# A change to a kernel

A Trainium2 kernel in raw Bass. Each change is traced through the code before it is run; then its result is given, and at the end why.

## The inputs

From the reference program:

~~~python
D_MODEL = 1024
BATCH = 1
SEQ = 512
DEPTH = 2
N_META = 16
MIX_WIDTH = D_MODEL
POOL_WIDTH = MIX_WIDTH // 2
POOL_GROUPS = 4
POOL_GROUP_DIM = POOL_WIDTH // POOL_GROUPS
POOL_WINDOWS = (2, 4, 8, 16)
GLA_WIDTH = MIX_WIDTH - POOL_WIDTH
GLA_HEADS = 4
GLA_KEY_WIDTH = GLA_WIDTH // 2
GLA_DK = GLA_KEY_WIDTH // GLA_HEADS
GLA_DV = GLA_WIDTH // GLA_HEADS
GLA_GATE_RANK = 16
GLA_GATE_TEMP = 16.0
GLA_CHUNK = 64
GLA_PAD = GLA_CHUNK - N_META
D_FF = 2816
IN_PROJ_COLS = POOL_WIDTH + 2 * GLA_KEY_WIDTH + 2 * GLA_WIDTH + GLA_GATE_RANK
DEEPNORM_ALPHA = (2.0 * DEPTH) ** 0.25
DEEPNORM_BETA = (8.0 * DEPTH) ** -0.25
LN_EPS = 1e-5
RMS_EPS = 1e-6
kernel_name = "hymba_pool_gla_macaron_deepnorm"
_drawn_inputs = setup_inputs
def setup_inputs(seed: int = 0) -> dict:
    key = jax.random.key(seed)
    ks = jax.random.split(key, 24)
    f32 = jnp.float32
    def nrm(k, shape, scale):
        return jax.random.normal(k, shape, f32) * scale
    L = DEPTH
    return {
        "x": nrm(ks[0], (BATCH, SEQ, D_MODEL), 1.0),
        "meta_tokens": nrm(ks[1], (N_META, D_MODEL), 1.0),
        "ffn1_w_gate": nrm(ks[2], (L, D_MODEL, D_FF), D_MODEL ** -0.5),
        "ffn1_w_up": nrm(ks[3], (L, D_MODEL, D_FF), D_MODEL ** -0.5),
        "ffn1_w_down": nrm(ks[4], (L, D_FF, D_MODEL), DEEPNORM_BETA * D_FF ** -0.5),
        "ln1_g": 1.0 + nrm(ks[5], (L, D_MODEL), 0.02),
        "ln1_b": nrm(ks[6], (L, D_MODEL), 0.02),
        "w_in": nrm(ks[7], (L, D_MODEL, IN_PROJ_COLS), D_MODEL ** -0.5),
        "w_gate_up": nrm(ks[8], (L, GLA_GATE_RANK, GLA_KEY_WIDTH), GLA_GATE_RANK ** -0.5),
        "b_gate": nrm(ks[9], (L, GLA_KEY_WIDTH), 0.1),
        "w_pool": nrm(ks[10], (L, POOL_GROUPS, POOL_GROUP_DIM, POOL_GROUP_DIM), POOL_GROUP_DIM ** -0.5),
        "pool_scale": 1.0 + nrm(ks[11], (L, POOL_WIDTH), 0.1),
        "gla_norm_g": 1.0 + nrm(ks[12], (L, GLA_WIDTH), 0.02),
        "w_out": nrm(ks[13], (L, MIX_WIDTH, D_MODEL), DEEPNORM_BETA * MIX_WIDTH ** -0.5),
        "ln2_g": 1.0 + nrm(ks[14], (L, D_MODEL), 0.02),
        "ln2_b": nrm(ks[15], (L, D_MODEL), 0.02),
        "ffn2_w_gate": nrm(ks[16], (L, D_MODEL, D_FF), D_MODEL ** -0.5),
        "ffn2_w_up": nrm(ks[17], (L, D_MODEL, D_FF), D_MODEL ** -0.5),
        "ffn2_w_down": nrm(ks[18], (L, D_FF, D_MODEL), DEEPNORM_BETA * D_FF ** -0.5),
        "ln3_g": 1.0 + nrm(ks[19], (L, D_MODEL), 0.02),
        "ln3_b": nrm(ks[20], (L, D_MODEL), 0.02),
    }
def setup_inputs(seed=0):
    import zlib
    import numpy as np
    out = dict(_drawn_inputs(seed))
    spreads = {}
    factors = {'b_gate': 6.077, 'gla_norm_g': 8.0}
    for name, (base, spread) in spreads.items():
        noise = np.random.default_rng([zlib.crc32(name.encode()), seed]).standard_normal(out[name].shape)
        drawn = base * np.exp(spread * noise) if base else spread * noise
        out[name] = __import__('jax').numpy.asarray(drawn.astype(out[name].dtype))
    for name, factor in factors.items():
        out[name] = (out[name] * factor).astype(out[name].dtype)
    return out
~~~

## The kernel

This version passes the check below. Parts that the changes do not touch are left out, as marked.

~~~python
from contextlib import ExitStack
import concourse.bass as bass
from concourse import mybir
F32 = mybir.dt.float32
F32R = mybir.dt.float32r
I32 = mybir.dt.int32
ALU = mybir.AluOpType
ACT = mybir.ActivationFunctionType
P = 128
D = 1024
SEQ = 512
DEPTH = 2
META = 16
T = SEQ + META
HALF = T // 2
KC = D // P
FF = 2816
MT = FF // P
PHASES = ((0, 8), (8, 8), (16, 6))
POOL_W = 512
GROUPS = 4
KEY_W = 256
HEADS = 4
DK = 64
DV = 128
RANK = 16
GATE_TEMP = 16.0
WINDOWS = (2, 4, 8, 16)
ALPHA = (2.0 * DEPTH) ** 0.25
DVE_CENTERS = 4
QUARTERS = 4
RMS_ROWS = HEADS * QUARTERS
LN_EPS = 1e-5
RMS_EPS = 1e-6
SLOTS = 4
RAWS = 2
TILES = 8
PIECE = TILES * P
CH = 128
NCH = SEQ // CH
TAIL = NCH * CH
LEVELS = (64, 32, 16, 8, 4, 2, 1)
FFN_PIECES = 2 * MT + len(PHASES) * KC
MIX_IN = 16
MIX_OUT = 8
LAYER_PIECES = 2 * FFN_PIECES + MIX_IN + MIX_OUT
IN_TILES = (4, 5, 6, 7, 8, 9, 10, 11, 0, 1, 2, 3, 12, 13, 14, 15)
C_LN = 0
C_BG = 48
C_PS = 50
C_GN = 54
C_WP = 64
C_GU = C_WP + GROUPS * P
C_GL = C_GU + KEY_W
C_ALL = C_GL + KC * RANK
CLASSIC = 4
BAND = 4
BLOCK = BAND * P
FAST = MT - CLASSIC
S_ORDER = (1, 3, 2, 4)
V_ORDER = (3, 1, 2, 4)
GROUPS_ORDER = ([("q", 0), ("q", 1), ("k", 0), ("k", 1)] + [("v", h) for h in range(4)]
# ... lines 63 to 65 left out
def gate_piece(l, f, m):
    phase = max(p for p, (m0, _) in enumerate(PHASES) if m0 <= m)
    return l * LAYER_PIECES + (f * (FFN_PIECES + MIX_IN + MIX_OUT) + 2 * m + KC * phase + 1)
def down_piece(l, f, p, mo):
    return l * LAYER_PIECES + (f * (FFN_PIECES + MIX_IN + MIX_OUT) + 2 * sum(PHASES[p]) + KC * p + mo + 1)
def first_piece(l, f):
    return l * LAYER_PIECES + f * (FFN_PIECES + MIX_IN + MIX_OUT)
def fast_index(l, f, m):
    return (2 * l + f) * FAST + m - CLASSIC
def whole(n):
    r = n % LAYER_PIECES
    if FFN_PIECES <= r < FFN_PIECES + MIX_IN + MIX_OUT:
        return True
    r -= 0 if r < FFN_PIECES else FFN_PIECES + MIX_IN + MIX_OUT
    for p, (m0, nm) in enumerate(PHASES):
        at = 2 * m0 + KC * p
        if at <= r < at + 2 * nm:
            return m0 + (r - at) // 2 < CLASSIC
    return True
def stream_ready(l, idx):
    kind, n = GROUPS_ORDER[idx]
    if kind == "w":
        return "pw_acc", l * 4 + (n + 1)
    if kind in "pg":
        done = 4 * (kind == "g") + n // 2
        if n % 2 == 0:
            return "out_acc", l * 8 + (done + 1)
        return "piece_done", l * LAYER_PIECES + (FFN_PIECES + MIX_IN + done + 1)
    base = {"q": 0, "k": 2, "v": 4, "u": 8, "r": 12}[kind]
    return "piece_done", l * LAYER_PIECES + (FFN_PIECES + base + n + 1)
START_ORDER = (("piece", 0), ("x", 0), ("piece", 1), ("piece", 2), ("x", 1), ("x", 2), ("piece", 3),
               ("x", 3), ("x", 4), ("x", 5), ("x", 6), ("x", 7))
START_LOW_ORDER = (("piece", 0), ("piece", 1), ("piece", 2), ("x", 0), ("x", 1), ("x", 2), ("piece", 3),
                   ("x", 3), ("x", 4), ("x", 5), ("x", 6), ("x", 7))
ALL = (0, HALF, 2)
OWN = (META, SEQ, 1)
def halved(span):
    return (span[0], (T - span[0]) // 2, 2)
def stat_blocks(span):
    return (T // 6, 6) if span == ALL else (SEQ // 4, 4)
def build(nc, x_t, stream, params, out_t):
    ctx = ExitStack()
    with ctx:
        def sb(name, shape, dt=F32, where=ctx):
            return where.enter_context(nc.sbuf_tensor(name, shape, dt))
        def sem(name):
            return ctx.enter_context(nc.semaphore(name))
# ... lines 113 to 115 left out
        X = sb("X", [P, KC, T])
# ... lines 117 to 183 left out
        PS = [ctx.enter_context(nc.psum_tensor(f"PS{i}", [P, 2, 512], F32)) for i in range(4)]
        def pair(i, span=ALL):
            return PS[i][:, 0:span[2], 0:span[1]]
        def rank_weights():
            return par[:, C_GL:C_ALL].rearrange("p (k r) -> p k r", r=RANK)
        def halves(ap, span=ALL):
            return ap[:, span[0]:T].rearrange("p (a b) -> p a b", a=span[2])
        def part(i, span, p):
            return PS[i][:, p, 0:halved(span)[1]]
        def tokens(span, p):
            n = halved(span)[1]
            return slice(span[0] + p * n, span[0] + (p + 1) * n)
        def matmul_parts(ps, span):
            first, n, count = span
            return [(PS[ps][:, i, 0:n], slice(first + i * n, first + (i + 1) * n)) for i in range(count)]
# ... lines 199 to 212 left out
        S = {n: sem(n) for n in names}
# ... lines 214 to 218 left out
        LN_PER = 3
        def wait_piece(eng, n):
            eng.wait_ge(lo_done[n % SLOTS], n // SLOTS + 1)
        def wait_raw(eng, n):
            eng.wait_ge(raw_full[n % RAWS], 16 * ((n - SLOTS) // RAWS + 1))
        def wait_stream(eng, l, idx):
            name, value = stream_ready(l, idx)
            eng.wait_ge(S[name], value)
# ... lines 227 to 243 left out
        def _(pool):
            def split(n):
                slot = n % SLOTS
                pool.wait_ge(S["raw_hi"], n + 1)
                nc.gpsimd.tensor_tensor(w_lo[:, slot, :], raw[:, slot % RAWS, :], w_hi[:, slot, :].bitcast(F32),
                                        ALU.subtract).then_inc(lo_done[slot], 1)
            nc.gpsimd.memset(level_mask[:, :, :], 1).then_inc(S["consts"], 1)
            nc.gpsimd.memset(ident_mask[:, :], 0).then_inc(S["consts"], 1)
# ... lines 252 to 270 left out
            for n in range(SLOTS, DEPTH * LAYER_PIECES):
                if whole(n):
                    split(n)
            pool.wait_ge(S["mean_first_copied"], DEPTH * LN_PER)
            pool.wait_ge(S["mean_copied"], DEPTH * LN_PER)
            for k in range(DVE_CENTERS, KC):
                nc.gpsimd.tensor_tensor(X[:, k, META:T], X[:, k, META:T], mean[:, META:T],
                                        ALU.subtract).then_inc(S["pool_centered"], 1)
        @block.tensor
        def _(pe):
            def tile_products(o, tok, slot, t, k, rhs_hi, rhs_lo, first, last):
                hi = w_hi[:, slot, t * P:(t + 1) * P]
                lo = w_lo[:, slot, t * P:(t + 1) * P]
                nc.tensor.matmul(o, hi, rhs_hi[:, k, tok], start=first, stop=False)
                nc.tensor.matmul(o, hi, rhs_lo[:, k, tok], start=False, stop=False)
                return nc.tensor.matmul(o, lo, rhs_hi[:, k, tok], start=False, stop=last)
# ... lines 287 to 289 left out
                def with_high(j, o, tok):
                    nc.tensor.matmul(o, hi[j], x_hi[:, k, tok], start=k == 0, stop=False)
                    nc.tensor.matmul(o, lo[j], x_hi[:, k, tok], start=False, stop=False)
# ... lines 293 to 314 left out
            def product(ps, slot, rhs_hi, rhs_lo, n, t0=0, span=ALL):
                for k in range(n):
                    for o, tok in matmul_parts(ps, span):
                        m = tile_products(o, tok, slot, t0 + k, k, rhs_hi, rhs_lo, k == 0, k == n - 1)
                return m
            def last_product(ps, slot, rhs_hi, rhs_lo, n, t0, span):
                for p, (o, tok) in enumerate(matmul_parts(ps, halved(span))):
                    for k in range(n):
                        m = tile_products(o, tok, slot, t0 + k, k, rhs_hi, rhs_lo, k == 0, k == n - 1)
                    m.then_inc(S["acc_first" if p == 0 else "piece_done"], 1)
            def fast_product(o, hi, lo, rhs_hi, rhs_lo, start, stop):
                for k in range(BAND):
                    w = slice(k * P, (k + 1) * P)
                    nc.tensor.matmul(o, hi[:, w], rhs_hi[:, k, :], start=start and k == 0, stop=False,
                                     skip_group_check=True)
                    nc.tensor.matmul(o, hi[:, w], rhs_lo[:, k, :], start=False, stop=False, skip_group_check=True)
                    m = nc.tensor.matmul(o, lo[:, w], rhs_hi[:, k, :], start=False, stop=stop and k == BAND - 1,
                                         skip_group_check=True)
                return m
# ... lines 334 to 345 left out
                def mixed(j):
                    return v_hi[:, j - 1, :, 0:n], v_lo[:, j - 1, :, 0:n]
                def summed(j):
                    pe.wait_ge(S["s_lo_done"], 4 * i + j)
                    return s_hi[:, j - 1, :], s_lo[:, j - 1, :]
# ... lines 351 to 364 left out
            def ffn(l, f, span):
                F22, FP, FD = l * 44 + 22 * f, first_piece(l, f), l * 32 + 16 * f
                LN = l * LN_PER + 2 * f
# ... lines 368 to 412 left out
            def ln_stats(LN, span):
                n_tok, blocks = stat_blocks(span)
                def columns(bank, sums, p):
                    for c in range(p * blocks // 2, (p + 1) * blocks // 2):
                        tok = slice(span[0] + c * n_tok, span[0] + (c + 1) * n_tok)
                        m = nc.tensor.matmul(PS[0][0:n_tok, bank, c:c + 1], sums[:, tok], ones_mean[:, 0:1],
                                             start=True, stop=True)
                    return m
                def spread_mean(p):
                    return nc.tensor.matmul(part(1, span, p), ones_mean[:, :], sum_x[:, tokens(span, p)],
                                            start=True, stop=True)
                def spread_rstd(p):
                    return nc.tensor.matmul(part(3, span, p), ones[0:n_tok, :], diag[0:n_tok, tokens(span, p)],
                                            start=True, stop=True)
# ... lines 427 to 432 left out
                columns(1, sum_sq, 0)
                spread_mean(0).then_inc(S["mean_first"], 1)
                pe.wait_ge(S["s1_done"], LN * 7 + 7)
                columns(0, sum_x, 1).then_inc(S["mean_acc"], 1)
                pe.wait_ge(S["s2_done"], LN * 7 + 7)
                columns(1, sum_sq, 1).then_inc(S["msq_acc"], 1)
                pe.wait_ge(S["resid_done"], LN * KC + KC)
                spread_mean(1).then_inc(S["mean_spread"], 1)
                pe.wait_ge(S["diag_first"], LN + 1)
                spread_rstd(0).then_inc(S["rstd_first"], 1)
                pe.wait_ge(S["diag_done"], LN + 1)
                spread_rstd(1).then_inc(S["rstd_spread"], 1)
            def group_free(l, idx):
                kind, n = GROUPS_ORDER[idx]
                at = {"q": ("qkv_evac", 8, n), "k": ("qkv_evac", 8, 2 + n), "v": ("qkv_evac", 8, 4 + n),
                      "u": ("u_evac", 4, n), "w": ("w_evac", 4, n), "r": ("sr_evac", 4, n),
                      "p": ("wop_evac", 8, n)}.get(kind)
                if kind == "g":
                    pe.wait_ge(S["resid_done"], l * 24 + (8 + n + 1))
                else:
                    pe.wait_ge(S[at[0]], l * at[1] + (at[2] + 1))
            def mixer(l, span):
                FP = l * LAYER_PIECES + FFN_PIECES
                LN = l * LN_PER + 1
# ... lines 457 to 467 left out
                def project(idx, span=ALL):
                    wait_piece(pe, FP + pieces[0])
                    group_free(l, idx - 2)
                    product(idx % 2, pieces[0] % 4, x_hi, x_lo, KC, span=span).then_inc(S["piece_done"], 1)
                    pieces[0] += 1
                def pool_product(idx, g):
                    pe.wait_ge(S["pool_done"], l * 4 + (g + 1))
                    group_free(l, idx - 2)
                    for half in range(2):
                        m = nc.tensor.matmul(PS[idx % 2][:, half, 0:HALF], par[:, C_WP + g * P:C_WP + (g + 1) * P],
                                             ft[:, g % 2, half * HALF:(half + 1) * HALF], start=True, stop=True)
                    m.then_inc(S["pw_acc"], 1)
                def gate_logits():
                    pe.wait_ge(S["glr_done"], l + 1)
                    for t in range(2):
                        for half in range(2):
                            m = nc.tensor.matmul(PS[2 + t][:, half, 0:HALF],
                                                 par[0:2 * RANK, C_GU + t * P:C_GU + (t + 1) * P],
                                                 glr[:, half * HALF:(half + 1) * HALF], start=True, stop=True)
                        m.then_inc(S["z_acc"], 1)
                def rows(h):
                    return slice((h % 2) * DK, (h % 2 + 1) * DK)
                def by_row_tiles():
                    return [(2 * hp + odd, c) for hp in range(2) for c in range(NCH) for odd in range(2)]
                def even_tails(product):
                    product(0)
                    product(2).then_inc(S["row_sync"], 1)
                def odd_tails(product):
                    product(1)
                    return product(3)
                def diagonal():
                    pe.wait_ge(S["qkv_evac"], l * 8 + 4)
                    pe.wait_ge(S["zb_done"], l * 2 + 2)
                    for h, c in by_row_tiles():
                        tok = slice(c * CH, (c + 1) * CH)
                        m = nc.tensor.matmul(PS[2 + h % 2][:, h // 2, tok], qk[rows(h), 2 + h // 2, tok],
                                             qk[rows(h), h // 2, tok], start=True, stop=True)
                    m.then_inc(S["diag_acc"], 1)
                def tail_diagonal(h):
                    return nc.tensor.matmul(PS[3][0:META, 0, place(h) * META:(place(h) + 1) * META],
                                            qk[rows(h), 2 + h // 2, TAIL:T], qk[rows(h), h // 2, TAIL:T],
                                            start=True, stop=True)
                def v_transpose(h):
                    pe.wait_ge(S["qkv_evac"], l * 8 + (4 + h + 1))
                    if h > 0:
                        pe.wait_ge(S["v_tok_done"], l * 4 + h)
                        pe.wait_ge(S["v_tail_done"], l * 4 + h)
                    for c in range(NCH):
                        nc.tensor.transpose(PS[3][:, 1, c * CH:(c + 1) * CH], ft[:, h % 2, c * CH:(c + 1) * CH], ident[:, :])
                    nc.tensor.transpose(PS[3][0:META, 0, 256:256 + DV], ft[:, h % 2, TAIL:T],
                                        ident[:, :]).then_inc(S["vtr_acc"], 1)
                def k_transpose(t):
                    pe.wait_ge(S["kdec_done"], l + 1)
                    if t == 0:
                        pe.wait_ge(S["v_tok_done"], l * 4 + 4)
                    else:
                        pe.wait_ge(S["kd_tok_done"], l * 2 + 1)
                    for c in range(NCH):
                        m = nc.tensor.transpose(PS[3][:, 1, c * CH:(c + 1) * CH], kdec[:, t, c * CH:(c + 1) * CH], ident[:, :])
                    m.then_inc(S["ktr_acc"], 1)
# ... lines 528 to 537 left out
                    def tail_level(h):
                        return nc.tensor.matmul(PS[3][0:META, 0, place(h) * 8:(place(h) + 1) * 8],
                                                kt[rows(h), i % 2, h // 2, TAIL:T], qt[rows(h), i % 2, h // 2, 256:264],
                                                start=True, stop=True)
# ... lines 542 to 551 left out
                def chunk_updates(t):
                    pe.wait_ge(S["kd_tok_done"], l * 2 + 2)
                    if t == 1:
                        pe.wait_ge(S["s_done"], l * 2 + 1)
                    pe.wait_ge(S["consts_dve"], 1)
                    for h in (2 * t, 2 * t + 1):
                        for c in range(NCH):
                            m = nc.tensor.matmul(PS[3][rows(h), 1, c * DV:(c + 1) * DV], kd_tok[:, t, c, rows(h)],
                                                 v_tok[:, h, c, :], start=True, stop=True)
                    m.then_inc(S["u_acc"], 1)
# ... lines 562 to 579 left out
                def mean_squares():
                    pe.wait_ge(S["osq_done"], l * 4 + 4)
                    pe.wait_ge(S["o_done"], l * 4 + 4)
                    for h in range(HEADS):
                        for q in range(QUARTERS):
                            row = h * QUARTERS + q
                            tok = slice(first + q * n_quarter, first + (q + 1) * n_quarter)
                            m = nc.tensor.matmul(PS[2][0:RMS_ROWS, 0, 0:n_quarter],
                                                 rms_comb[:, RMS_ROWS - 1 - row:2 * RMS_ROWS - 1 - row],
                                                 ex[:, h, tok], start=row == 0, stop=row == RMS_ROWS - 1)
                    m.then_inc(S["ms_acc"], 1)
                def spread_rms(h):
                    pe.wait_ge(S["masks"], 1)
                    pe.wait_ge(S["rms_inv"], l + 1)
                    if h >= 2:
                        pe.wait_ge(S["o_scaled"], l * 4 + (h - 1))
                    for q in range(QUARTERS):
                        row = h * QUARTERS + q
                        bank, at = divmod(q * n_quarter, span[1])
                        m = nc.tensor.matmul(PS[2 + h % 2][:, bank, at:at + n_quarter],
                                             ident[0:RMS_ROWS, row:row + 1].to_broadcast([RMS_ROWS, P]),
                                             rms_rows[:, 0:n_quarter], start=True, stop=True)
                    m.then_inc(S["rms_spread"], 1)
                def out_product(idx, mo, part, rhs_hi, rhs_lo):
                    piece = MIX_IN + part * 4 + mo // 2
                    if mo % 2 == 0:
                        wait_piece(pe, FP + piece)
                    group_free(l, idx - 2)
                    if part == 1 and mo == KC - 1:
                        last_product(idx % 2, piece % 4, rhs_hi, rhs_lo, 4, 4, span)
                        return
                    m = product(idx % 2, piece % 4, rhs_hi, rhs_lo, 4, 4 * (mo % 2), span)
                    m.then_inc(S["out_acc" if mo % 2 == 0 else "piece_done"], 1)
# ... lines 613 to 655 left out
                def pool_part(mo):
                    out_product(20 + mo, mo, 0, yp_hi, yp_lo)
# ... lines 658 to 675 left out
            def layer(l, span):
                ffn(l, 0, ALL)
                ln_stats(l * LN_PER, ALL)
                mixer(l, span)
                ln_stats(l * LN_PER + 1, span)
                ffn(l, 1, span)
                ln_stats(l * LN_PER + 2, span)
# ... lines 683 to 686 left out
        def _(act):
            def silu_of(m, F22, layout):
                nc.scalar.activation(halves(silu, layout), pair(2 * (m % 2), layout), ACT.Silu).then_inc(S["silu_done"], 1)
            def h_high(m, m0, F22, span):
                act.wait_ge(S["prod_done"], F22 + (m + 1))
                nc.scalar.activation(h_hi[:, m - m0, span[0]:T], prod[:, span[0]:T], ACT.Copy).then_inc(S["h_hi_done"], 1)
            def v_high(l, f, j, n):
                act.wait_ge(S["v_sum_done"], 4 * (2 * l + f) + V_ORDER.index(j) + 1)
                nc.scalar.activation(v_hi[:, j - 1, :, 0:n], v_sum[:, j - 1, :, 0:n], ACT.Copy).then_inc(S["v_hi_done"], 1)
            def sum_high(i, j):
                act.wait_ge(S["s_sum_done"], 4 * i + S_ORDER.index(j) + 1)
                if i > 0:
                    act.wait_ge(S[("p5_acc", "p6_acc", "p7_acc", "p3_acc")[j - 1]], i)
                nc.scalar.activation(s_hi[:, j - 1, :], s_sum[:, j - 1, :], ACT.Copy).then_inc(S["s_hi_done"], 1)
            def high_part(n, part):
                act.wait_ge(S["piece_done"], n - SLOTS + 1)
                wait_raw(act, n)
                nc.scalar.activation(w_hi[:, n % SLOTS, part], raw[:, n % RAWS, part], ACT.Copy).then_inc(S["raw_hi"], 1)
            def up_high(n):
                high_part(n, slice(BLOCK, 2 * BLOCK))
# ... lines 707 to 778 left out
            def high(l, n):
                if n >= LAYER_PIECES and type(l) is int and l == DEPTH - 1:
                    return
                act.wait_ge(S["piece_done"], l * LAYER_PIECES + (n - SLOTS + 1))
                act.wait_ge(raw_full[n % RAWS], l * (16 * LAYER_PIECES // RAWS) + 16 * ((n - SLOTS) // RAWS + 1))
                nc.scalar.activation(w_hi[:, n % SLOTS, :], raw[:, n % RAWS, :], ACT.Copy).then_inc(S["raw_hi"], 1)
            def squares(l, r, n, per_piece, span):
                LN = l * LN_PER + r
                act.wait_ge(S["consts_dve"], 1)
                nc.scalar.activation(warm[:, 1:2], warm[:, 0:1], ACT.Sqrt).then_inc(S["warm_done"], 1)
                for k in range(KC):
                    if k == KC - 1:
# ... lines 791 to 793 left out
                        nc.scalar.activation(sq[:, k % 2, tok], X[:, k, tok], ACT.Square).then_inc(S["sq_first"], 1)
                        tok = tokens(span, 1)
                    else:
                        tok = slice(span[0], T)
# ... lines 798 to 804 left out
            def norm(l, r, n, span, final=False):
                LN = l * LN_PER + r
                act.wait_ge(S["par_loaded"], l * 16 + 16)
                def copy_mean(p):
                    return nc.scalar.activation(mean[:, tokens(span, p)], part(1, span, p), ACT.Copy)
                act.wait_ge(S["mean_first"], LN + 1)
                copy_mean(0).then_inc(S["mean_first_copied"], 1)
                act.wait_ge(S["var_done"], LN + 1)
                n_tok, blocks = stat_blocks(span)
                nc.scalar.activation(col_std[0:n_tok, 0:blocks], col_var[0:n_tok, 0:blocks], ACT.Sqrt)\
                    .then_inc(S["std_done"], 1)
                act.wait_ge(S["mean_spread"], LN + 1)
                copy_mean(1).then_inc(S["mean_copied"], 1)
                g = C_LN + 16 * r
                def affine(out, k, tok):
                    normed = X[:, k, tok] if final else xhat[:, k % 2, tok]
                    return nc.scalar.activation(out[:, k, tok], normed, ACT.Identity, bias=par[:, g + 8 + k:g + 9 + k],
                                                scale=par[:, g + k:g + k + 1])
                for k in range(KC):
                    tok = slice(span[0], T)
                    if k == 0:
                        act.wait_ge(S["xhat_first"], LN + 1)
                        if not final:
                            affine(x_hi, 0, tokens(span, 0)).then_inc(S["x_hi_first"], 1)
                            tok = tokens(span, 1)
                    act.wait_ge(S["xhat_done"], LN * KC + (k + 1))
                    if not final:
                        affine(x_hi, k, tok).then_inc(S["x_hi_done"], 1)
                    affine(X, k, slice(span[0], T)).then_inc(S["x_full_done"], 1)
                    if k == 0:
                        high(l, n + SLOTS)
            def mixer(l, span):
                def evac(idx, out, scale=1.0):
                    wait_stream(act, l, idx)
                    nc.scalar.activation(halves(out), pair(idx % 2), ACT.Copy, scale=scale).then_inc(S["qkv_evac"], 1)
                def exp_of(i):
                    act.wait_ge(S["arg_done"], l * 8 + (i + 2))
                    e = ex[:, 2 * (i % 2):2 * (i % 2) + 2, :] if LEVELS[i] <= META // 2 else \
                        ex[:, 2 * (i % 2):2 * (i % 2) + 2, 0:SEQ]
                    nc.scalar.activation(e, e, ACT.Exp, scale=1.0 / GATE_TEMP).then_inc(S["exp_done"], 1)
                def v_to_tokens(h):
                    act.wait_ge(S["vtr_acc"], l * 4 + (h + 1))
                    nc.scalar.activation(v_tok[:, h, :, :].rearrange("p c d -> p (c d)"), PS[3][:, 1, :],
                                         ACT.Copy).then_inc(S["v_tok_done"], 1)
                def k_to_tokens(t):
                    act.wait_ge(S["ktr_acc"], l * 2 + (t + 1))
                    nc.scalar.activation(kd_tok[:, t, :, :].rearrange("p c d -> p (c d)"), PS[3][:, 1, :],
                                         ACT.Copy).then_inc(S["kd_tok_done"], 1)
# ... lines 853 to 860 left out
                for t in range(2):
                    act.wait_ge(S["z_acc"], l * 2 + (t + 1))
                    nc.scalar.activation(halves(bcum[:, t, :]), pair(2 + t), ACT.Identity,
                                         bias=par[:, C_BG + t:C_BG + t + 1]).then_inc(S["zb_done"], 1)
                act.wait_ge(S["abs_done"], l + 1)
# ... lines 866 to 900 left out
                for h, idx in enumerate((15, 17, 18, 19)):
                    wait_stream(act, l, idx)
                    nc.scalar.activation(halves(s_r[:, h, :], span), pair(idx % 2, span), ACT.Silu).then_inc(S["sr_evac"], 1)
                    high(l, n0 + 12 + h)
                for h in range(HEADS):
                    act.wait_ge(S["o_done"], l * 4 + (h + 1))
                    nc.scalar.activation(ex[:, h, :], qk[:, h, :], ACT.Square).then_inc(S["osq_done"], 1)
                def o_high(h):
                    act.wait_ge(S["o_fin"], l * 4 + (h + 1))
                    nc.scalar.activation(x_hi[:, h, span[0]:T], qk[:, h, span[0]:T], ACT.Copy).then_inc(S["o_hi_done"], 1)
# ... lines 911 to 938 left out
            def layer(l, span):
                ffn(l, 0, ALL)
                norm(l, 0, FFN_PIECES - 1, ALL)
                mixer(l, span)
                norm(l, 1, FFN_PIECES + MIX_IN + MIX_OUT - 1, span)
                ffn(l, 1, span)
                norm(l, 2, LAYER_PIECES - 1, span, final=span == OWN)
            for l in range(DEPTH - 1):
                layer(l, ALL)
# ... lines 948 to 951 left out
        def _(dve):
            V = nc.vector
            def product_of(m, F22, layout, scale):
                V.scalar_tensor_tensor(out=halves(prod, layout), in0=pair(2 * (m % 2) + 1, layout), scalar=scale,
                                       in1=halves(silu, layout), op0=ALU.mult, op1=ALU.mult).then_inc(S["prod_done"], 1)
            def h_low(m, m0, F22, span):
                dve.wait_ge(S["h_hi_done"], F22 + (m + 1))
                V.tensor_tensor(h_lo[:, m - m0, span[0]:T], prod[:, span[0]:T], h_hi[:, m - m0, span[0]:T].bitcast(F32),
                                ALU.subtract).then_inc(S["h_lo_done"], 1)
            def fast_prod(l, f, m, F22, span):
                dve.wait_ge(S["silu_done"], F22 + (m + 1))
                dve.wait_ge(S["piece_done"], gate_piece(l, f, m) + 1)
                dve.wait_ge(S["c22_done"], fast_index(l, f, m) + 1)
                dve.wait_ge(S["h_lo_done"], F22 + m)
                product_of(m, F22, halved(span), -0.5)
            def v_sums(l, f, span, js):
                n = halved(span)[1]
                early, late = tokens(span, 0), tokens(span, 1)
                b11, b12 = X[:, 0:BAND, early], X[:, 0:BAND, late]
                b21, b22 = X[:, BAND:KC, early], X[:, BAND:KC, late]
                at = 4 * (2 * l + f)
                v = [v_sum[:, j, :, 0:n] for j in range(4)]
                for j in js:
                    if j == 3:
                        x = V.tensor_tensor(v[2], b22, b12, ALU.subtract)
                    elif j == 1:
                        x = V.tensor_tensor(v[0], b11, b12, ALU.subtract)
                    elif j == 2:
                        dve.wait_ge(S["v_sum_done"], at + 1)
                        x = V.scalar_tensor_tensor(out=v[1], in0=v[2], scalar=-1.0, in1=b11, op0=ALU.mult, op1=ALU.subtract)
                    else:
                        dve.wait_ge(S["v_sum_done"], at + 3)
                        x = V.scalar_tensor_tensor(out=v[3], in0=v[1], scalar=-1.0, in1=b21, op0=ALU.mult, op1=ALU.subtract)
                    x.then_inc(S["v_sum_done"], 1)
            def v_low(l, f, span, j):
                n = halved(span)[1]
                dve.wait_ge(S["v_hi_done"], 4 * (2 * l + f) + V_ORDER.index(j) + 1)
                V.tensor_tensor(v_lo[:, j - 1, :, 0:n], v_sum[:, j - 1, :, 0:n], v_hi[:, j - 1, :, 0:n].bitcast(F32),
                                ALU.subtract).then_inc(S["v_lo_done"], 1)
            def w_sums(i, gate, js):
                low, high = slice(0, BLOCK), slice(BLOCK, 2 * BLOCK)
                g, u = raw[:, gate % RAWS, :], raw[:, (gate + 1) % RAWS, :]
                for j in js:
# ... lines 995 to 1008 left out
                    x.then_inc(S["s_sum_done"], 1)
            def raw_low(n, part):
                dve.wait_ge(S["raw_hi"], n + 1)
                V.tensor_tensor(w_lo[:, n % SLOTS, part], raw[:, n % RAWS, part], w_hi[:, n % SLOTS, part].bitcast(F32),
                                ALU.subtract).then_inc(lo_done[n % SLOTS], 1)
            def sum_low(i, j):
                dve.wait_ge(S["s_hi_done"], 4 * i + j)
                V.tensor_tensor(s_lo[:, j - 1, :], s_sum[:, j - 1, :], s_hi[:, j - 1, :].bitcast(F32),
                                ALU.subtract).then_inc(S["s_lo_done"], 1)
            def pair_low(gate):
                raw_low(gate, slice(0, 2 * BLOCK))
                raw_low(gate + 1, slice(BLOCK, 2 * BLOCK))
            def ffn(l, f, span):
                F22, FP = l * 44 + 22 * f, first_piece(l, f)
                n = halved(span)[1]
                piece = 0
                v_sums(l, f, span, (3, 1))
                for p, (m0, nm) in enumerate(PHASES):
# ... lines 1027 to 1079 left out
                    if p == len(PHASES) - 1:
                        if f == 0:
                            dve.wait_ge(S["par_loaded"], l * 16 + 16)
                            dve.wait_ge(S["rank_hi_done"], l + 1)
                            V.tensor_tensor(w_rank[:, :, RANK:2 * RANK], rank_weights(),
                                            w_rank[:, :, 0:RANK].bitcast(F32), ALU.subtract).then_inc(S["rank_lo_done"], 1)
                        resid(l * LN_PER + 2 * f, lambda mo: ("piece_done", down_piece(l, f, p, mo)), 4, span)
                        break
                    i = fast_index(l, f, m0 + nm)
                    nxt = FP + piece + KC
                    for mo in range(KC):
                        dve.wait_ge(S["piece_done"], down_piece(l, f, p, mo))
                        if p == 0:
                            V.scalar_tensor_tensor(out=halves(X[:, mo, :], span), in0=halves(X[:, mo, :], span), scalar=ALPHA,
                                                   in1=pair(mo % 4, span), op0=ALU.mult, op1=ALU.add).then_inc(S["down_evac"], 1)
                        else:
                            dve.wait_ge(S["down_evac"], l * 32 + 16 * f + 8)
                            V.tensor_tensor(halves(X[:, mo, :], span), halves(X[:, mo, :], span), pair(mo % 4, span),
                                            ALU.add).then_inc(S["down_evac"], 1)
                        if mo == 4:
# ... lines 1100 to 1110 left out
            def resid(LN, ready, pairs, span):
                tok = slice(span[0], T)
                def add_square(k):
                    dve.wait_ge(S["sq_done"], LN * KC + (k + 1))
                    if k == 1:
                        V.tensor_tensor(sum_sq[:, tok], sq[:, 0, tok], sq[:, 1, tok], ALU.add).then_inc(S["s2_done"], 1)
                    elif k > 1:
                        dve.wait_ge(S["s2_done"], LN * 7 + (k - 1))
                        V.tensor_tensor(sum_sq[:, tok], sum_sq[:, tok], sq[:, k % 2, tok], ALU.add).then_inc(S["s2_done"], 1)
                for mo in range(KC - 1):
                    name, value = ready(mo)
                    dve.wait_ge(S[name], value)
                    V.tensor_tensor(halves(X[:, mo, :], span), halves(X[:, mo, :], span), pair(mo % pairs, span),
                                    ALU.add).then_inc(S["resid_done"], 1)
                    if mo >= 1:
                        add_square(mo - 1)
                        dve.wait_ge(S["resid_done"], LN * KC + (mo + 1))
                        if mo > 1:
                            dve.wait_ge(S["s1_done"], LN * 7 + (mo - 1))
                        V.tensor_tensor(sum_x[:, tok], X[:, 0, tok] if mo == 1 else sum_x[:, tok], X[:, mo, tok],
                                        ALU.add).then_inc(S["s1_done"], 1)
                add_square(KC - 2)
                k = KC - 1
                dve.wait_ge(S["s1_done"], LN * 7 + 6)
                for p in range(2):
                    h = tokens(span, p)
                    if p == 0:
                        dve.wait_ge(S["acc_first"], LN + 1)
                    else:
                        name, value = ready(k)
                        dve.wait_ge(S[name], value)
                    V.tensor_tensor(X[:, k, h], X[:, k, h], part(k % pairs, span, p), ALU.add)\
                        .then_inc(S["resid_done" if p else "resid_first"], 1)
                    dve.wait_ge(S["resid_done" if p else "resid_first"], LN * KC + KC if p else LN + 1)
                    V.tensor_tensor(sum_x[:, h], sum_x[:, h], X[:, k, h], ALU.add).then_inc(S["s1_done" if p else "s1_first"], 1)
                    dve.wait_ge(S["s2_done"], LN * 7 + 6)
                    dve.wait_ge(S["sq_done" if p else "sq_first"], LN * KC + KC if p else LN + 1)
                    V.tensor_tensor(sum_sq[:, h], sum_sq[:, h], sq[:, k % 2, h], ALU.add)\
                        .then_inc(S["s2_done" if p else "s2_first"], 1)
            def norm(LN, span, final=False):
                n_tok, blocks = stat_blocks(span)
                tok = slice(span[0], T)
                def center(k, h=tok):
                    out = X[:, k, h] if final else xhat[:, k % 2, h]
                    return V.tensor_tensor(out, X[:, k, h], mean[:, h], ALU.subtract)
                def scale_first(p):
                    h = tokens(span, p)
                    x = X[:, 0, h] if final else xhat[:, 0, h]
                    return V.tensor_tensor(x, x, part(3, span, p), ALU.mult)
                def scale(k):
                    x = halves(X[:, k, :] if final else xhat[:, k % 2, :], halved(span))
                    V.tensor_tensor(x, x, pair(3, halved(span)), ALU.mult).then_inc(S["xhat_done"], 1)
                def diagonals(p):
                    n = blocks // 2
                    return V.tensor_tensor(diag[0:n_tok, tokens(span, p)].rearrange("p (c i) -> p c i", i=n_tok),
                                           ident[0:n_tok, 0:n_tok].rearrange("p (o i) -> p o i", o=1)
                                           .to_broadcast([n_tok, n, n_tok]),
                                           col_rstd[0:n_tok, p * n:(p + 1) * n].rearrange("p (c o) -> p c o", o=1)
                                           .to_broadcast([n_tok, n, n_tok]), ALU.mult)
                dve.wait_ge(S["mean_acc"], LN + 1)
                V.tensor_copy(col_mean[0:n_tok, 0:blocks], PS[0][0:n_tok, 0, 0:blocks]).then_inc(S["mean_done"], 1)
                dve.wait_ge(S["mean_done"], LN + 1)
                V.tensor_tensor(col_mean_sq[0:n_tok, 0:blocks], col_mean[0:n_tok, 0:blocks], col_mean[0:n_tok, 0:blocks],
                                ALU.mult).then_inc(S["mean_sq_done"], 1)
                dve.wait_ge(S["mean_sq_done"], LN + 1)
                dve.wait_ge(S["msq_acc"], LN + 1)
                V.scalar_tensor_tensor(out=col_var[0:n_tok, 0:blocks], in0=PS[0][0:n_tok, 1, 0:blocks], scalar=LN_EPS,
                                       in1=col_mean_sq[0:n_tok, 0:blocks], op0=ALU.add, op1=ALU.subtract)\
                    .then_inc(S["var_done"], 1)
                dve.wait_ge(S["mean_first_copied"], LN + 1)
                center(0, tokens(span, 0)).then_inc(S["centered_first"], 1)
                dve.wait_ge(S["std_done"], LN + 1)
                V.reciprocal(col_rstd[0:n_tok, 0:blocks], col_std[0:n_tok, 0:blocks]).then_inc(S["rstd_done"], 1)
                dve.wait_ge(S["masks"], 1)
                dve.wait_ge(S["rstd_done"], LN + 1)
                diagonals(0).then_inc(S["diag_first"], 1)
                diagonals(1).then_inc(S["diag_done"], 1)
                dve.wait_ge(S["mean_copied"], LN + 1)
                center(0, tokens(span, 1)).then_inc(S["centered"], 1)
                if final:
                    for k in range(1, DVE_CENTERS):
                        center(k).then_inc(S["centered"], 1)
                dve.wait_ge(S["rstd_first"], LN + 1)
                dve.wait_ge(S["centered_first"], LN + 1)
                scale_first(0).then_inc(S["xhat_first"], 1)
                dve.wait_ge(S["rstd_spread"], LN + 1)
                dve.wait_ge(S["centered"], LN * KC + 1)
                scale_first(1).then_inc(S["xhat_done"], 1)
                if final:
                    for k in range(1, KC):
                        if k < DVE_CENTERS:
                            dve.wait_ge(S["centered"], LN * KC + (k + 1))
                        else:
                            dve.wait_ge(S["pool_centered"], k - DVE_CENTERS + 1)
                        scale(k)
                    return
                def lo(k):
                    dve.wait_ge(S["x_full_done"], LN * KC + (k + 1))
                    V.tensor_tensor(x_lo[:, k, tok], X[:, k, tok], x_hi[:, k, tok].bitcast(F32),
                                    ALU.subtract).then_inc(S["x_lo_done"], 1)
                center(1).then_inc(S["centered"], 1)
                for k in range(1, KC):
                    dve.wait_ge(S["centered"], LN * KC + (k + 1))
                    scale(k)
                    lo(k - 1)
                    if k < KC - 1:
                        center(k + 1).then_inc(S["centered"], 1)
                lo(KC - 1)
            def mixer(l, span):
                tok = slice(span[0], T)
                pair_exp = [ex[:, 0:2, :], ex[:, 2:4, :]]
                steps = {"pool": 0, "kq": 0, "arg": 0}
                def step(name, total, ins):
                    steps[name] = steps.get(name, 0) + 1
                    ins.then_inc(S[name], 1)
                    dve.wait_ge(S[name], l * total + steps[name])
                dve.wait_ge(S["glr_acc"], l + 1)
                V.tensor_copy(halves(glr[:, :]), PS[2][0:2 * RANK, :, 0:HALF]).then_inc(S["glr_done"], 1)
                V.memset(acc_a[:, :, :, :], 0.0).then_inc(S["acc_zero"], 1)
                dve.wait_ge(S["zb_done"], l * 2 + 2)
                V.scalar_tensor_tensor(out=ex[:, 0:2, :], in0=bcum[:, :, :], scalar=-1.0, in1=bcum[:, :, :],
                                       op0=ALU.mult, op1=ALU.max).then_inc(S["abs_done"], 1)
                dve.wait_ge(S["ln_done"], l + 1)
                step("b_step", 2, V.scalar_tensor_tensor(out=bcum[:, :, :], in0=bcum[:, :, :], scalar=0.0,
                                                         in1=ex[:, 0:2, :], op0=ALU.min, op1=ALU.subtract))
                step("b_step", 2, V.tensor_tensor_scan(bcum[:, 0, :], chunk_mask[:, :], bcum[:, 0, :], 0.0,
                                                       ALU.mult, ALU.add))
# ... lines 1238 to 1240 left out
                def chunks(ap, n=CH, upto=SEQ):
                    return ap[:, :, 0:upto].rearrange("p t (c i) -> p t c i", i=n)
                b4 = chunks(bcum)
                for t in range(2):
                    i = V.tensor_tensor(chunks(pair_exp[1])[:, t], b4[:, t, :, CH - 1:CH].to_broadcast([P, NCH, CH]),
                                        b4[:, t], ALU.subtract)
                    i.then_inc(S["arg_done"] if t == 1 else S["arg_step"], 1)
                dve.wait_ge(S["exp_done"], l * 9 + 1)
# ... lines 1249 to 1251 left out
                def arguments(i):
                    s = LEVELS[i]
                    upto = T if s <= META // 2 else SEQ
                    e = chunks(pair_exp[i % 2], 2 * s, upto)
                    b = chunks(bcum, 2 * s, upto)
                    nb = upto // (2 * s)
                    for t in range(2):
                        ref = b[:, t, :, s - 1:s].to_broadcast([P, nb, s])
                        V.tensor_tensor(e[:, t, :, 0:s], ref, b[:, t, :, 0:s], ALU.subtract).then_inc(S["arg_step"], 1)
                        x = V.tensor_tensor(e[:, t, :, s:2 * s], b[:, t, :, s:2 * s], ref, ALU.subtract)
                        x.then_inc(S["arg_step"] if t == 0 else S["arg_done"], 1)
                def decayed(i):
# ... lines 1264 to 1298 left out
                def v_tail_copy(h):
                    dve.wait_ge(S["vtr_acc"], l * 4 + (h + 1))
                    V.tensor_copy(v_tail[:, h, :], PS[3][0:META, 0, 256:256 + DV]).then_inc(S["v_tail_done"], 1)
                def pool_windows(g, idx):
                    u = ft[:, g % 2, :]
                    wait_stream(dve, l, idx)
                    if g < 2:
                        dve.wait_ge(S["vtr_acc"], l * 4 + (g + 3))
                    V.tensor_copy(halves(u), pair(idx % 2)).then_inc(S["u_evac"], 1)
                    dve.wait_ge(S["u_evac"], l * 4 + (g + 1))
                    src = u
# ... lines 1310 to 1316 left out
                    step("pool_step", 14, V.tensor_tensor(src[:, 0:w], src[:, 0:w], inv_count[:, 0:w], ALU.mult))
                    V.tensor_tensor(u[:, 0:w], src[:, 0:w], u[:, 0:w], ALU.subtract).then_inc(S["arg_step"], 1)
                    V.scalar_tensor_tensor(out=u[:, w:T], in0=src[:, w:T], scalar=1.0 / w, in1=u[:, w:T],
                                           op0=ALU.mult, op1=ALU.subtract).then_inc(S["pool_done"], 1)
                    dve.wait_ge(S["pool_done"], l * 4 + (g + 1))
                def pool_out(g, idx):
                    wait_stream(dve, l, idx)
                    ps_scale = par[:, C_PS + g:C_PS + g + 1]
                    V.tensor_scalar(halves(yp_hi[:, g, :]), pair(idx % 2), ps_scale, None, ALU.mult).then_inc(S["wsplit_step"], 1)
                    V.tensor_scalar(halves(win[:, 0, :]), pair(idx % 2), ps_scale, None, ALU.mult).then_inc(S["wsplit_step"], 1)
                    dve.wait_ge(S["wsplit_step"], l * 8 + (2 * g + 2))
                    V.tensor_tensor(yp_lo[:, g, :], win[:, 0, :], yp_hi[:, g, :].bitcast(F32),
                                    ALU.subtract).then_inc(S["w_evac"], 1)
                    dve.wait_ge(S["masks"], 1)
                    dve.wait_ge(S["w_evac"], l * 4 + (g + 1))
                def states(t):
                    dve.wait_ge(S["u_acc"], l * 2 + (t + 1))
                    step("s_step", 6, V.tensor_copy(state[:, t, 0, :], PS[3][:, 1, 0:DV]))
                    for c in range(1, NCH):
                        x = V.scalar_tensor_tensor(out=state[:, t, c, :], in0=state[:, t, c - 1, :],
                                                   scalar=elast[:, t, c:c + 1], in1=PS[3][:, 1, c * DV:(c + 1) * DV],
                                                   op0=ALU.mult, op1=ALU.add)
                        if c < NCH - 1:
                            step("s_step", 6, x)
                    x.then_inc(S["s_done"], 1)
                def take_o(h):
                    dve.wait_ge(S["o_acc"], l * 4 + (h + 1))
                    V.tensor_copy(qk[:, h, 0:SEQ], PS[2 + h % 2][:, 0, :]).then_inc(S["arg_step"], 1)
                    V.tensor_copy(qk[:, h, TAIL:T], PS[2 + h % 2][:, 1, 0:META]).then_inc(S["o_done"], 1)
                def finish_o(h):
                    dve.wait_ge(S["rms_spread"], l * 4 + (h + 1))
                    V.tensor_tensor(halves(qk[:, h, :], span), halves(qk[:, h, :], span), pair(2 + h % 2, span),
                                    ALU.mult).then_inc(S["o_scaled"], 1)
                    dve.wait_ge(S["o_scaled"], l * 4 + (h + 1))
                    V.scalar_tensor_tensor(out=qk[:, h, tok], in0=qk[:, h, tok], scalar=par[:, C_GN + h:C_GN + h + 1],
                                           in1=s_r[:, h, tok], op0=ALU.mult, op1=ALU.mult).then_inc(S["o_fin"], 1)
                def split_o(h):
                    dve.wait_ge(S["o_hi_done"], l * 4 + (h + 1))
                    V.tensor_tensor(x_lo[:, h, tok], qk[:, h, tok], x_hi[:, h, tok].bitcast(F32),
                                    ALU.subtract).then_inc(S["o_lo_done"], 1)
                def take_pool_part(mo):
                    idx = 20 + mo
                    wait_stream(dve, l, idx)
                    V.scalar_tensor_tensor(out=halves(X[:, mo, :], span), in0=halves(X[:, mo, :], span), scalar=ALPHA,
                                           in1=pair(idx % 2, span), op0=ALU.mult, op1=ALU.add).then_inc(S["wop_evac"], 1)
                dve.wait_ge(S["masks"], 1)
                dve.wait_ge(S["diag_acc"], l + 1)
# ... lines 1364 to 1447 left out
            for kind, n in START_LOW_ORDER:
                if kind == "piece":
                    dve.wait_ge(S["raw_hi"], n + 1)
                    V.tensor_tensor(w_lo[:, n, :], raw_first[:, n, :], w_hi[:, n, :].bitcast(F32),
                                    ALU.subtract).then_inc(lo_done[n], 1)
                else:
                    if n == 0:
                        dve.wait_ge(S["x_hi_first"], 1)
                    dve.wait_ge(S["x_hi_done"], n + 1)
                    V.tensor_tensor(x_lo[:, n, :], X[:, n, :], x_hi[:, n, :].bitcast(F32),
                                    ALU.subtract).then_inc(S["x_lo_done"], 1)
            dve.wait_ge(S["consts_dve"], 1)
            for n in range(SLOTS):
                wait_piece(dve, n)
            def layer(l, span):
                ffn(l, 0, ALL)
                norm(l * LN_PER, ALL)
                mixer(l, span)
                norm(l * LN_PER + 1, span)
                ffn(l, 1, span)
                norm(l * LN_PER + 2, span, final=span == OWN)
            for l in range(DEPTH - 1):
                layer(l, ALL)
            layer(DEPTH - 1, OWN)
def place(h):
    return 2 * (h % 2) + h // 2
def tiles(w):
    k, m = w.shape
    return w.reshape(k // 128, 128, m // 128, 128).transpose(2, 1, 0, 3)
def kernel(x, meta_tokens, ffn1_w_gate, ffn1_w_up, ffn1_w_down, ln1_g, ln1_b, w_in, w_gate_up, b_gate, w_pool,
# ... lines 1478 to 1481 left out
    A = np.asarray
# ... lines 1483 to 1486 left out
    for l in range(DEPTH):
        for f, (wg, wu, wd) in enumerate(((ffn1_w_gate, ffn1_w_up, ffn1_w_down), (ffn2_w_gate, ffn2_w_up, ffn2_w_down))):
# ... lines 1489 to 1496 left out
            if f == 0:
                stream[n:n + MIX_IN] = tiles(A(w_in)[l][:, :16 * P])[list(IN_TILES)]
                n += MIX_IN
                wo = tiles(A(w_out)[l])
                for part in range(2):
                    for mo in range(0, KC, 2):
                        stream[n, :, 0:4] = wo[mo, :, 4 * part:4 * part + 4]
                        stream[n, :, 4:8] = wo[mo + 1, :, 4 * part:4 * part + 4]
                        n += 1
        for r, (g, b) in enumerate(((ln1_g, ln1_b), (ln2_g, ln2_b), (ln3_g, ln3_b))):
# ... lines 1507 to 1517 left out
    aps = [nc.dram_tensor(name, a.shape, F32, kind="ExternalInput").ap() for name, a in arrays.items()]
    out = nc.dram_tensor("out_t", (D, SEQ), F32, kind="ExternalOutput").ap()
# ... lines 1520 to 1523 left out
~~~

## The check

Each version is built for the chip and then run in the instruction-level simulator with its race detector on. The run must end, and the outputs must be finite and agree with the reference within bounds. A version can fail by a data race, a semaphore race, a deadlock, NaN or inf, wrong values, a read of memory that it has not written, or a refusal by the build. The simulator fills memory that was never written with NaN and refuses most reads of bytes that still belong to an earlier tile. The race detector takes semaphore waits and drains, with what follows from them, as order. Queue order serves between TensorE's matmuls and transposes, except in the row-tile case below; on another engine it does not order a compute instruction's write after an earlier compute instruction's read, whatever the distance. It also counts as data races, when nothing orders them, two engines on one PSUM bank and 32-partition quadrant, reads included; two matmuls from different row tiles of one tiling mode into one bank and quadrant; and two Pool instructions in which different Q7 cores both read or both write the same 16 partitions, the cores being counted from each operand's start partition. A wait on an engine's compute instruction covers its earlier compute instructions. Most reads of SBUF or PSUM bytes last written under another tensor's name are refused, padding included.

## Change 1, to the kernel above

~~~diff
--- before.py
+++ after.py
@@ -1153,6 +1153,14 @@
                 def center(k, h=tok):
                     out = X[:, k, h] if final else xhat[:, k % 2, h]
                     return V.tensor_tensor(out, X[:, k, h], mean[:, h], ALU.subtract)
+                def center_first(p):
+                    h = tokens(span, p)
+                    if final:
+                        return V.tensor_tensor(X[:, 0, h], X[:, 0, h], part(1, span, p), ALU.subtract)
+                    return center(0, h)
+                def center_spread(k):
+                    x = halves(X[:, k, :], halved(span))
+                    return V.tensor_tensor(x, x, pair(1, halved(span)), ALU.subtract)
                 def scale_first(p):
                     h = tokens(span, p)
                     x = X[:, 0, h] if final else xhat[:, 0, h]
@@ -1177,19 +1185,19 @@
                 V.scalar_tensor_tensor(out=col_var[0:n_tok, 0:blocks], in0=PS[0][0:n_tok, 1, 0:blocks], scalar=LN_EPS,
                                        in1=col_mean_sq[0:n_tok, 0:blocks], op0=ALU.add, op1=ALU.subtract)\
                     .then_inc(S["var_done"], 1)
-                dve.wait_ge(S["mean_first_copied"], LN + 1)
-                center(0, tokens(span, 0)).then_inc(S["centered_first"], 1)
+                dve.wait_ge(S["mean_first" if final else "mean_first_copied"], LN + 1)
+                center_first(0).then_inc(S["centered_first"], 1)
                 dve.wait_ge(S["std_done"], LN + 1)
                 V.reciprocal(col_rstd[0:n_tok, 0:blocks], col_std[0:n_tok, 0:blocks]).then_inc(S["rstd_done"], 1)
                 dve.wait_ge(S["masks"], 1)
                 dve.wait_ge(S["rstd_done"], LN + 1)
                 diagonals(0).then_inc(S["diag_first"], 1)
                 diagonals(1).then_inc(S["diag_done"], 1)
-                dve.wait_ge(S["mean_copied"], LN + 1)
-                center(0, tokens(span, 1)).then_inc(S["centered"], 1)
+                dve.wait_ge(S["mean_spread" if final else "mean_copied"], LN + 1)
+                center_first(1).then_inc(S["centered"], 1)
                 if final:
                     for k in range(1, DVE_CENTERS):
-                        center(k).then_inc(S["centered"], 1)
+                        center_spread(k).then_inc(S["centered"], 1)
                 dve.wait_ge(S["rstd_first"], LN + 1)
                 dve.wait_ge(S["centered_first"], LN + 1)
                 scale_first(0).then_inc(S["xhat_first"], 1)
~~~

### Trace

1. The hunks, in the diff's order.
 - Hunk 1, in the DVE `norm`, adds `center_first(p)`. With `final` it does `X[:, 0, h] - part(1, span, p)`, reading PS[1] bank p; otherwise it calls `center(0, h)`.
 - Hunk 1 also adds `center_spread(k)`, which subtracts `pair(1, halved(span))` (PS[1], banks 0 and 1) from X[:, k] in place.
 - Hunk 2a makes the DVE's first wait `mean_first` instead of `mean_first_copied` when `final`, and calls `center_first(0)`.
 - Hunk 2b makes the second wait `mean_spread` instead of `mean_copied` when `final`, and calls `center_first(1)`.
 - Hunk 2c makes k = 1..3 use `center_spread(k)`. The SBUF buffer `mean` is no longer read by the DVE in the final norm. No hunk touches ACT, PE or Pool.

2. Shapes and operands of the new instructions. The final norm has span = OWN = (16, 512, 1) and l = 1, so LN = 1*3 + 2 = 5. `halved(span)` is (16, (528-16)//2, 2) = (16, 256, 2). `tokens(span, 0)` is 16:272 and `tokens(span, 1)` is 272:528. `part(1, span, p)` is PS[1][:, p, 0:256], 256 wide, which matches. In `center_spread`, `halves` gives X[:, k, 16:528] as [P, 2, 256], and `pair(1, (16,256,2))` is PS[1][:, 0:2, 0:256]. The shapes agree. Each instruction has one SBUF and one PSUM tensor input in fp32, and VectorE may take at most one tensor input from PSUM, as the Trainium skill's PSUM page states. The output is in SBUF. The operands are legal.

3. Are the PSUM bytes written, with the right values, before each read? PE does `spread_mean(0).then_inc(S["mean_first"], 1)` into bank 0, tokens 16:272, and `spread_mean(1).then_inc(S["mean_spread"], 1)` into bank 1, tokens 272:528. Each fires once per norm, so the sixth norm needs the value 6 = LN + 1, and the waits use LN + 1. `center_first(0)` reads bank 0 after mean_first >= 6. `center_first(1)` and `center_spread(1..3)` come after mean_spread >= 6, which also covers the earlier `spread_mean(0)`. The mean values are the ones the SBUF copy would hold, so the arithmetic is right.

4. Does PE collide with the new reads? While `center_first(0)` reads PS[1] bank 0, PE may run `spread_mean(1)`, which writes bank 1. It may also run the `columns` matmuls, which write PS[0]. `spread_rstd` writes PS[3]. The banks differ, so no PE pair arises.

5. Are in-place writes of X ordered after the other readers? For X[:, 0, 16:272] the readers are ACT's `squares`, covered by the DVE's sq_done waits in `resid`, and the DVE's own sum_x at mo = 1, covered by s1_done >= LN*7 + 6. X[:, 1..3] get the same coverage, and the last sums do not read them. Pool centers k = 4..7 only. These hold.

6. Who else touches PS[1] in the final norm? The ACT `norm` is unchanged, and `copy_mean` does not depend on `final`:
 `return nc.scalar.activation(mean[:, tokens(span, p)], part(1, span, p), ACT.Copy)`
 `act.wait_ge(S["mean_first"], LN + 1)`
 `copy_mean(0).then_inc(S["mean_first_copied"], 1)`
 So ACT reads PS[1][:, 0, 0:256] on all 128 partitions after mean_first >= 6. The changed DVE reads the same bank and quadrants after the same mean_first >= 6.

7. Does something else order `copy_mean(0)` against `center_first(0)`? Take first whether the DVE follows ACT. The DVE waits before it are mean_acc >= 6 (PE), mean_done and mean_sq_done (DVE), msq_acc >= 6 (PE), then mean_first >= 6 (PE). The PE increments behind them wait on s1_done, s2_done and the like, which come from the DVE and from ACT's squares. The last of those is sq_done at LN*KC + KC, from an ACT instruction before `norm` begins. None lies at or after `copy_mean(0)`. The first DVE wait that covers it is `dve.wait_ge(S["std_done"], LN + 1)`, since the Sqrt follows the copy on ACT, and that wait stands after `center_first(0)`.

8. Take next whether ACT follows the DVE. `copy_mean(0)` has only mean_first in front of it in `norm`, and mean_first does not depend on `centered_first`, which the DVE raises afterwards. The wait `var_done` on ACT comes after the copy, and `var_done` itself comes before `center_first(0)`. No order exists in this direction either. Two engines read one PSUM bank and quadrant unordered, and the check counts reads. The Trainium skill's PSUM page reports ScalarE-read against VectorE-read on one bank × quadrant as a collision, even on the same bytes.

9. The second pair. ACT does `act.wait_ge(S["mean_spread"], LN + 1)` then `copy_mean(1)` on bank 1. The DVE waits for mean_spread >= 6 and runs `center_first(1)` on bank 1, then `center_spread(1)`, (2) and (3) on banks 0 and 1. The std_done wait covers ACT up to the Sqrt and so clears bank 0 by now, but `copy_mean(1)` is after the Sqrt. The DVE no longer waits for mean_copied, so bank 1 is an unordered pair as well. PE's rstd_first and rstd_spread do not come from `copy_mean(1)`.

10. Remaining places. Pool still waits for `mean_first_copied` and `mean_copied` at DEPTH * LN_PER = 6 and reads `mean`, which ACT still writes. `centered` is still raised once by `center_first(1)` and three times by k = 1..3, so the waits LN*KC + 1 to LN*KC + 4 are met and nothing hangs. With `final` false, both waits and `center(0, h)` are as before.

11. Weighing. Values, counts, shapes and operands hold. The fault is that ACT's `copy_mean(p)` and the DVE's new PSUM reads share PS[1] bank 0, then bank 1, with only PE's semaphore ahead of both. The absence of order holds on every schedule, and the bank 0 pair is met first. The forecast is a data race reported as a PSUM bank conflict in the last layer's final norm.

Verdict before the run: it fails with a data race (chance of passing: 4 in 100).

### Result

The version failed with a data race.

~~~text
PsumBankConflict: PSUM bank conflict (core 0): DVE READ(PS1) and the earlier Activation READ(PS1) both use PSUM bank 2, partitions 0-31, and nothing orders them: the earlier instruction is Activation instruction #1272 and engine DVE is only synchronized with Activation instructions through #1271.
Prior Instruction I-19751 : ACT Activation wait:S[mean_first]>=6 out=[dt.float32@mean_set+16:[[528, 128], [1, 256]]] in=[dt.float32@PS1_set:[[1024, 128], [1, 256]], 0, 1, 0] func=ActivationFunctionType.Copy  update:S[mean_first_copied]++1
Current Instruction I-24098 : DVE TensorTensor wait:S[mean_first]>=6 out=[dt.float32@X_set+16:[[4224, 128], [1, 256]]] in=[dt.float32@X_set+16:[[4224, 128], [1, 256]], dt.float32@PS1_set:[[1024, 128], [1, 256]]] op=AluOpType.subtract  update:S[centered_first]++1
~~~

## Trying a fix

Steps 6 to 8 found this pair: Activation #1272 (I-19751) is `copy_mean(0)` and DVE I-24098 is `center_first(0)`, both behind mean_first >= 6; DVE's knowledge ends at #1271. Step 9's bank 1 pair needs order too. ACT's copies can follow the DVE, keeping the shorter waits.

~~~diff
--- before.py
+++ after.py
@@ -809,4 +809,6 @@
                     return nc.scalar.activation(mean[:, tokens(span, p)], part(1, span, p), ACT.Copy)
                 act.wait_ge(S["mean_first"], LN + 1)
+                if final:
+                    act.wait_ge(S["centered_first"], LN + 1)
                 copy_mean(0).then_inc(S["mean_first_copied"], 1)
                 act.wait_ge(S["var_done"], LN + 1)
@@ -815,4 +817,6 @@
                     .then_inc(S["std_done"], 1)
                 act.wait_ge(S["mean_spread"], LN + 1)
+                if final:
+                    act.wait_ge(S["centered"], LN * KC + DVE_CENTERS)
                 copy_mean(1).then_inc(S["mean_copied"], 1)
                 g = C_LN + 16 * r
~~~

`centered_first` reaches 6 before any DVE wait on `std_done`, so the first copy cannot deadlock. `centered` reaches 5*8 + 4 = 44 after `center_spread(3)`, which needs the Sqrt but not `copy_mean(1)`. Both bank pairs become ordered, and Pool still gets its copies. The new risk is a cycle through these waits or a count off in a left-out line; the printed lines show neither. Chance of passing: 92 in 100.

The patched version passed the check.

The run confirms that the patched version has both orders; neither added wait was tested alone, and it was not run on a chip. It is a cure: `copy_mean(0)` comes after `center_first(0)`, and `copy_mean(1)` after all the DVE's reads of PS[1] in this norm. "ACT's copies can follow the DVE" is not the whole order on bank 0: `center_spread(1)` to `center_spread(3)` read it after `copy_mean(0)`, and the DVE's wait on `std_done`, raised by the Sqrt that follows the copy, orders those reads. Given up are ACT's overlap and the early Sqrt, now behind `center_first(0)`; Pool's centering waits for `center_spread(3)`. "before any DVE wait on `std_done`" holds within the final norm only: earlier norms wait on it too.

## Why change 1 failed

The rule that decides comes from the check's statement: two engines on one PSUM bank and quadrant need an order, reads included. A semaphore from the producer that releases both readers gives none between them.

Before the change the DVE read the SBUF buffer `mean` behind `mean_first_copied` and `mean_copied`, so ACT alone read PS[1] here.

A chip could be harmed: the Trainium skill's PSUM page has ScalarE-read against VectorE-read on one bank and quadrant raising `PSUM_COLLISION`, with readers mostly getting wrong data.

The trace in hindsight. Steps 6 to 8 decided it and their conclusion holds: one `mean_first` value releases both readers, and neither direction has a wait between them.

Two side remarks are false, and neither changes the verdict. Step 4 says that PE may still run the `columns` matmuls during `center_first(0)`: the DVE has waited for `msq_acc` by then, and that wait covers the last of them. Step 8 says that `copy_mean(0)` has only mean_first in front of it in `norm`: `act.wait_ge(S["par_loaded"], l * 16 + 16)` stands there too, but it does not wait for anything that follows `center_first(0)`.

Step 9's second pair, on bank 1, is not in the message and was not run by itself. The printed code supports it, and the patched version lacks it, since `copy_mean(1)` waits there for `centered` at 5*8 + 4 = 44. Steps 4, 5 and 7 lean partly on `ln_stats` and `squares`, some lines of which are left out; step 5's `sq_done` increments are among them. The pass supports the values and operands of steps 2 and 3, whose new PSUM reads the patched version keeps.

To carry over. When an engine is moved from an SBUF copy to the PSUM source, check whether the engine that makes the copy still reads that bank, and whether the wait has moved from the copy's semaphore to the producer's.
